# A change to a kernel

A Trainium2 kernel in raw Bass. Each change is traced through the code before it is run; then its result is given, and at the end why.

## The inputs

From the reference program:

~~~python
D_MODEL = 1024
BATCH = 1
SEQ = 512
DEPTH = 2
GRID_W = 64
CTX_LEN = 256
N_MIXERS = 2
NORM_EPS = 1e-6
MLA_HEADS = 8
QK_NOPE = 128
QK_ROPE = 64
V_DIM = 128
Q_LORA = 256
KV_LORA = 128
MLA_WIDTH = MLA_HEADS * V_DIM
MLA_IN_WIDTH = Q_LORA + KV_LORA + QK_ROPE + MLA_WIDTH
ROPE_AXIS_DIM = QK_ROPE // 2
ROPE_THETA = 10000.0
Q_BLOCK = 128
FOURIER_WIDTH = D_MODEL
FOURIER_GROUPS = 8
FOURIER_GROUP_DIM = FOURIER_WIDTH // FOURIER_GROUPS
N_MLA_LAYERS = (DEPTH + 1) // 2
N_FOURIER_LAYERS = DEPTH // 2
ADA_STD = 0.5 * D_MODEL ** -0.5
DEPTH_2 = 1
MOBA_HEADS = 8
MOBA_HEAD_DIM = 64
MOBA_BLOCK = 256
MOBA_TOPK = 3
MOBA_Q_CHUNK = 32
GLA_HEADS = 4
GLA_DK = D_MODEL // 2 // GLA_HEADS
GLA_DV = D_MODEL // GLA_HEADS
GLA_GATE_RANK = 16
GLA_GATE_TAU = 16.0
GLA_CHUNK = 64
T5_BUCKETS = 32
T5_MAX_DIST = 128
D_FF = 4 * D_MODEL
EPS = 1e-6
MOBA_WIDTH = MOBA_HEADS * MOBA_HEAD_DIM
GLA_K_WIDTH = GLA_HEADS * GLA_DK
GLA_V_WIDTH = GLA_HEADS * GLA_DV
D_IN = sum(IN_SPLIT_SIZES)
def setup_inputs(seed=0):
    out = dict(first_inputs(seed))
    for name, value in second_inputs(seed + 1).items():
        if name != "x":
            out[name + "_2"] = value
    return out
def setup_inputs(seed=0):
    import zlib
    import numpy as np
    out = dict(_drawn_inputs(seed))
    spreads = {}
    factors = {'ctx': 7.263,
     'norm_g': 8.0,
     'b_ada': 3.451,
     'mla_g_qa': 8.0,
     'mla_g_kva': 8.0,
     'moba_q_norm_g_2': 8.0,
     'moba_k_norm_g_2': 8.0,
     'gla_gate_bias_2': 4.037,
     'gla_out_norm_g_2': 3.493,
     't5_bias_2': 3.232}
    for name, (base, spread) in spreads.items():
        noise = np.random.default_rng([zlib.crc32(name.encode()), seed]).standard_normal(out[name].shape)
        drawn = base * np.exp(spread * noise) if base else spread * noise
        out[name] = jnp.asarray(drawn.astype(out[name].dtype))
    for name, factor in factors.items():
        out[name] = (out[name] * factor).astype(out[name].dtype)
    return out
~~~

## The kernel

This version passes the check below. Parts that the changes do not touch are left out, as marked.

~~~python
import math
from contextlib import ExitStack
import numpy as np
import concourse.bass as bass
from concourse import mybir
P = 128
T = 512
TC = 256
TK = T + TC
D = 1024
KC = D // P
TT = T // P
EPS = 1e-6
NEG = -1e30
HEADS = 8
# ... lines 16 to 23 left out
MH = 8
MD = 64
BUCKETS = 32
MAX_DIST = 128
TOEP = T + P
GH = 4
DK = 128
DV = 256
RANK = 16
# ... lines 33 to 40 stand in the diff
for _n, _r in VECS:
    ROW[_n] = sum(r for _, r in VECS[:len(ROW)])
NROWS = sum(r for _, r in VECS)
def shape_constants():
    out = {}
    out["identity"] = np.eye(P, dtype=np.float32)
    pick = np.zeros((P, 224), np.float32)
# ... lines 48 to 85 left out
        self.sem, self.base, self.k = sem, 0, 0
# ... lines 87 to 95 left out
def build(nc, d):
# ... lines 97 to 101 left out
    with ctx:
        KB = 1024
        BASE = 16512
        def at(name, kb, shape, dt=f32):
            return nc.alloc_sbuf_tensor_at(name, shape, dt, offset=BASE + int(kb * KB))
        def sem(name):
            return ctx.enter_context(nc.semaphore(name))
        HT = at("residual", 0, [P, KC, T])
        UH = at("u_hi", 16, [P, KC, T], f32r)
        UL = at("u_lo", 32, [P, KC, T], f32r)
        RAW = at("w_raw", 48, [P, 2, KC * P])
        WH = at("w_hi", 56, [P, 4, KC * P], f32r)
        WL = at("w_lo", 72, [P, 4, KC * P], f32r)
        YH = at("y_hi", 88, [P, KC, T], f32r)
        YL = at("y_lo", 104, [P, KC, T], f32r)
        SG = at("gated", 120, [P, KC, T])
# ... lines 118 to 120 left out
        ONES = at("ones", 153, [P, P])
        COLS = at("cols", 153.5, [P, P])
        ADAL = [at(f"ada_lat{n}", 154 + 0.125 * n, [P, 24]) for n in range(2)]
        ADAC = at("ada_ctx", 154.25, [P, 16])
        MULL = [at(f"mul_lat{n}", 154.375 + 0.0625 * n, [P, KC]) for n in range(2)]
        MULC = at("mul_ctx", 154.5, [P, KC])
        CACT = at("c_act", 154.5625, [P, KC, 2])
        RSC = at("row_rstd", 154.6875, [P, 8])
        NMAX = at("neg_max", 154.75, [P, 4])
        PSUM_ = at("prob_sum", 154.8125, [P, 4])
        EPST = at("eps", 154.875, [P, 1])
# ... lines 132 to 136 left out
        SQ = at("squares", 160, [P, 2, T])
        E = at("stage", 164, [P, 2, T])
# ... lines 139 to 186 left out
        LWR = at("low_raw", 176, [P, KC, P])
        LWH, LWL = at("low_hi", 180, [P, KC, P], f32r), at("low_lo", 184, [P, KC, P], f32r)
        GLO = at("g_low", 188, [RANK, T])
        GUP = at("gate_up", 190, [RANK, T])
        MN = at("log_decay", 192, [P, GH, T])
        RST = at("chunk_starts", 202, [P, T])
        BT = at("decay_sum", 96, [P, GH, T])
        GQK = at("gqk", 168, [P, 4, T])
        SALL = at("states", 176, [P, NCH - 1, DV])
        SH, SL = at("states_hi", 183, [P, NCH - 1, DV], f32r), at("states_lo", 190, [P, NCH - 1, DV], f32r)
        KDH, KDL = at("kdec_hi", 197, [P, TT, DK], f32r), at("kdec_lo", 199, [P, TT, DK], f32r)
        AMH, AML = at("attn_hi", 201, [P, T], f32r), at("attn_lo", 203, [P, T], f32r)
# ... lines 199 to 205 stand in the diff
            return PB[:, b * T + o:b * T + o + n]
        def kv_bank(c):
            return bank(4 + 2 * (c % 2) + c // 4, DV, (c // 2) % 2 * DV)
        def f(ap):
            return ap.bitcast(f32)
        raw_full = [sem(f"raw_full{s}") for s in range(2)]
        hi_done = sem("w_hi_done")
        lo_done = sem("w_lo_done")
        tile_done = sem("tile_done")
# ... lines 215 to 249 left out
        o_mm, o_e, o_hi, o_lo = sem("pv_mm"), sem("o_gated"), sem("o_hi"), sem("o_lo")
# ... lines 251 to 267 left out
        M0 = TT * HEADS
        gm_s, bm_e = sem("gate_moba"), sem("branch_moba")
        s_low = sem("low_loaded")
        l_hi, l_lo, l_mm, l_cp, l_up = sem("low_hi_done"), sem("low_lo_done"), sem("low_mm"), sem("low_copied"), sem("gate_up_mm")
        l_abs, l_min, l_ln, b_done = sem("gate_abs"), sem("gate_min"), sem("gate_log"), sem("decay_done")
        g_raw, gv_hi, gv_lo = sem("gqk_copied"), sem("gv_hi_done"), sem("gv_lo_done")
        g_ex, g_e, g_hi, g_lo = sem("exp_done"), sem("qk_decayed"), sem("qk_hi_done"), sem("qk_lo_done")
        kd_d, kd_x, kd_e, kd_t = sem("kdec_exponent"), sem("kdec_exp"), sem("kdec_done"), sem("kdec_turned")
        kd_hi, kd_lo = sem("kdec_hi_done"), sem("kdec_lo_done")
# ... lines 277 to 283 stand in the diff
        toep = nc.dram_tensor("bias_scratch", (MH, P, TOEP), f32)
        OUT = at("out_rows", 16, [P, TT, D])
        block = ctx.enter_context(nc.Block())
        def raw_count(t0, i, j, per=4):
            return 16 * (t0 // 2 + j // 2 + 1) + (0 if i is None else 8 * per * i)
        def tile_no(t0, i, j, per=4):
            return t0 + j if i is None else per * i + (t0 + j)
# ... lines 291 to 300 left out
        def _(sp):
# ... lines 302 to 318 left out
            def load_tile(t0, i, j, src, k, per=4):
                if t0 or j >= 2:
                    sp.wait_ge(lo_done, tile_no(t0 - 1, i, j, per))
                sp.dma_start(RAW[:, j % 2, :].rearrange("p (k n) -> p k n", k=k), src.rearrange("(k p) n -> p k n", p=P))\
                    .then_inc(raw_full[j % 2], 16)
            def load(t0, n, w, c0):
                if n == 1:
                    for j in range(4):
                        load_tile(t0, None, j, w[:, c0 + j * P:c0 + (j + 1) * P], KC)
                else:
                    with sp.Fori(0, n) as i:
                        for j in range(4):
                            load_tile(t0, i, j, w[:, bass.ds(4 * P * i + (c0 + j * P), P)], KC)
# ... lines 332 to 339 left out
            sp.dma_start(toep.ap(), BROW[:].unsqueeze(1).to_broadcast([MH, P, TOEP])).then_inc(bias_out, 16)
# ... lines 341 to 346 left out
            for r in range(8):
                if r >= 2:
                    sp.wait_ge(ada_used, r - 1)
                if r == 3:
                    gate_tile(2)
                    gate_tile(3)
                    sp.wait_ge(tile_done, 4)
# ... lines 354 to 356 left out
            def head_weights(i):
                for j in range(4):
                    sp.wait_ge(lo_done, tile_no(HD - 1, i, j))
# ... lines 360 to 369 left out
            sp.wait_ge(o_lo, HEADS)
# ... lines 371 to 377 left out
            mw, kw, vw = MH * MD, GH * DK, GH * DV
            sp.wait_ge(f_lo, KC)
            sp.wait_ge(bias_out, 16)
            sp.dma_start(BIAS[:], bass.AP(toep, P - 1, [[TOEP - 1, P], [P * TOEP, MH], [1, T]])).then_inc(s_bias, 16)
            load(MV, 1, w, 2 * mw)
            with sp.Fori(0, 2) as i:
                for j in range(4):
                    load_tile(MQ, i, j, w[:, bass.ds(2 * P * i + (mw * (j // 2) + P * (j % 2)), P)], KC, 8)
                for j in range(4):
                    load_tile(MQ + 4, i, j, w[:, bass.ds(4 * P * i + (3 * mw + 2 * kw + vw + RANK + vw + P * j), P)], KC, 8)
            for j in range(4):
                load_tile(BM, None, j, d["w_branch_moba_2"][:, 2 * P * j:2 * P * (j + 1)], 4)
            sp.wait_ge(o_lo, HEADS + MH)
            sp.dma_start(CMASK[:], d["chunk_causal"]).then_inc(s_mask, 16)
            low = 3 * mw + 2 * kw + vw
            sp.dma_start(LWR[:], w[:, low:low + P].rearrange("(k p) n -> p k n", p=P)).then_inc(s_low, 16)
# ... lines 394 to 403 stand in the diff
            def quarter(i):
                for b in range(8):
                    c = slice(D * 3 + P * b, D * 3 + P * (b + 1)) if i is None else bass.ds(D * i + P * b, P)
                    load_tile(FF + 48 * (i is None) + (b // 4) * 4, i, b % 4, d["w_up_2"][:, c], KC, 16)
                for b in range(8):
                    r = slice(D * 3, D * 4) if i is None else bass.ds(D * i, D)
                    load_tile(FF + 48 * (i is None) + 8 + (b // 4) * 4, i, b % 4, d["w_down_2"][r, P * b:P * (b + 1)], KC, 16)
# ... lines 411 to 417 left out
            sp.wait_ge(out_s, 16 * TT)
        @block.gpsimd
        def _(pool):
            def split_lo(t0, i, j, per=4):
                pool.wait_ge(hi_done, tile_no(t0 + 1, i, j, per))
                pool.tensor_tensor(WL[:, j, :], RAW[:, j % 2, :], f(WH[:, j, :]), ALU.subtract).then_inc(lo_done, 1)
# ... lines 424 to 427 left out
            def add_square(n, c, slot):
                pool.wait_ge(norm["sq"], so_far(n, "sq") + c + 1)
                pool.wait_ge(norm["acc"], so_far(n, "acc") + c + 2)
                pool.tensor_tensor(ACC[:], ACC[:], SQ[:, slot, :], ALU.add).then_inc(norm["acc"], 1)
# ... lines 432 to 467 left out
            for j in range(4):
                pool.wait_ge(v_lo, j + 1)
                split_lo(MQ, None, j)
            with pool.Fori(0, 2) as i:
                for j in range(4):
                    split_lo(MQ + 4, i, j, 8)
                pool.wait_ge(q_lo, 4 * i + 4)
                for n in range(2):
                    for dst, src in ((VSH, VH), (VSL, VL)):
                        pool.tensor_copy(dst[:, n, :, :], f(src[:, :, bass.ds(2 * P * i + n * P, P)])).then_inc(vs_done, 1)
                for j in range(4):
                    split_lo(MQ + 8, i, j, 8)
            for j in range(4):
# ... lines 481 to 494 stand in the diff
                    split_lo(BG + 4, i, j)
            pool.wait_ge(norm["rstd"], so_far(2, "rstd") + 1)
            clear_sum(3)
            with pool.Fori(0, 2) as i:
                for j in range(4):
                    c = 4 * i + j
                    add_square(3, c, j % 2)
                    pool.wait_ge(norm["h"], so_far(3, "h") + c + 1)
                    split_lo(WO + 4, i, j)
            def quarter(i):
                t0 = FF + 48 * (i is None)
# ... lines 506 to 514 left out
        def _(act):
            def split_hi(t0, i, j, per=4):
                act.wait_ge(raw_full[j % 2], raw_count(t0, i, j, per))
                act.activation(WH[:, j, :], RAW[:, j % 2, :], ACT.Copy).then_inc(hi_done, 1)
            act.wait_ge(cols_done, 1)
            for n in range(2):
                act.activation(CACT[:, :, n], COLS[:, 8 * n:8 * n + 8], ACT.Silu).then_inc(cact_done, 1)
# ... lines 522 to 527 left out
            for m in range(TC // P):
                act.wait_ge(row_ss, TT + m)
                act.activation(JUNK[:], CTOK[:, m, :], ACT.Square, accum_out=RSC[:, TT + m:TT + m + 1]).then_inc(row_ss, 1)
            act.wait_ge(row_ss, 6)
            act.wait_ge(ones_set, 3)
            act.activation(RSC[:, 0:6], RSC[:, 0:6], ACT.Sqrt, scale=1.0 / D, bias=EPST[:]).then_inc(row_ss, 1)
# ... lines 534 to 541 left out
            for n in range(2 * KC):
                c, lat = n % KC, n < KC
                act.wait_ge(u0_e, n + 1)
                act.activation(UH[:, c, :] if lat else UCH[:, c, :], E[:, n % 2, 0:T if lat else TC], ACT.Copy).then_inc(u0_hi, 1)
            for j in range(4):
                act.wait_ge(tile_done, j + 1)
                if j < 2:
                    act.activation(CQ[:, j, :], bank(j), ACT.Copy).then_inc(a_raw, 1)
                    act.activation(SQ[:, j, :], bank(j), ACT.Square).then_inc(a_sq, 1)
# ... lines 551 to 577 left out
            with act.Fori(0, 2) as i:
# ... lines 579 to 597 left out
                def exps(j, q):
                    n = 16 * i + (4 * j + q)
                    act.wait_ge(s_max, n + 1)
                    act.activation(PA[:, q % 2, :], PB[:, (4 + 2 * (q % 2)) * T:(4 + 2 * (q % 2)) * T + TK], ACT.Exp, scale=MLA_SCALE,
                                   bias=NMAX[:, q % 2:q % 2 + 1], accum_out=PSUM_[:, q % 2:q % 2 + 1]).then_inc(s_exp, 1)
# ... lines 603 to 705 left out
            def u_hi(n):
                for c in range(KC):
                    act.wait_ge(norm["e"], so_far(n, "e") + c + 1)
                    act.activation(UH[:, c, :], E[:, c % 2, :], ACT.Copy).then_inc(norm["hi"], 1)
            u_hi(2)
            for m in range(TT):
                act.wait_ge(tile_done, MV + m + 1)
# ... lines 713 to 715 left out
            with act.Fori(0, 2) as i:
                def gate(j, b):
                    act.wait_ge(tile_done, tile_no(MQ + 5, i, j, 8))
                    act.activation(MX[:, 4 * i + j, :], bank(b), ACT.Copy).then_inc(gm_s, 1)
                    split_hi(MQ + 8, i, j, 8)
                act.wait_ge(o_lo, 4 * i + HEADS)
                for j in range(4):
                    act.wait_ge(tile_done, tile_no(MQ + 1, i, j, 8))
                    if j >= 2:
                        act.wait_ge(q_ss, 4 * i + (j - 1))
                    act.activation(SQ[:, j % 2, :], bank(j), ACT.Square).then_inc(q_sq, 1)
                    split_hi(MQ + 4, i, j, 8)
                act.wait_ge(q_ss, 4 * i + 4)
                act.activation(RROW[:], bank(4), ACT.Sqrt, scale=1.0 / MD, bias=EPST[:]).then_inc(q_rt, 1)
                gate(0, 6)
                for j in range(4):
                    act.wait_ge(q_e, 4 * i + (j + 1))
                    act.activation(QKH[:, j, :], E[:, j % 2, :], ACT.Copy).then_inc(q_hi, 1)
# ... lines 734 to 743 left out
                def output(m):
                    rows = slice(MD * (m % 2), MD * (m % 2 + 1))
                    act.wait_ge(o_mm, 4 * i + (HEADS + m + 1))
                    act.activation(YH[rows, 2 * i + m // 2, :], bank(m % 2)[rows, :], ACT.Copy).then_inc(o_hi, 1)
# ... lines 748 to 758 left out
                    turned(m, 2)
                    if m < 3:
                        exps(m + 1, 1)
                    turned(m, 3)
                    if m % 2 == 0:
                        gate(2 + m // 2, 2 + m // 2)
# ... lines 765 to 777 stand in the diff
                act.activation(BT[:, h, :], bank(h), ACT.Abs, bias=COLS[:, gb + h:gb + h + 1]).then_inc(l_abs, 1)
            act.wait_ge(l_abs, GH)
# ... lines 780 to 829 stand in the diff
                    c = 4 * i + j
                    act.wait_ge(tile_done, tile_no(BG + 1, i, j))
                    split_hi(BG + 4, i, j)
                    act.wait_ge(x_e, c + 1)
                    act.activation(UH[:, c, :], E[:, j % 2, :], ACT.Copy).then_inc(x_hi, 1)
            square_steps(3, WO)
            root(3, 4)
            u_hi(3)
            def quarter(i):
                t0 = FF + 48 * (i is None)
                at8 = lambda k: 24 + k if i is None else 8 * i + k
                for b in range(8):
                    j = b % 4
                    act.wait_ge(tile_done, tile_no(t0 + (b // 4) * 4 + 1, i, j, 16))
                    if b >= 2:
                        act.wait_ge(f_ylo, at8(b - 1))
                    act.activation(E[:, b % 2, :], bank(j), ACT.Relu).then_inc(f_r, 1)
                    split_hi(t0 + (b // 4) * 4 + 4, i, j, 16)
                    act.wait_ge(f_r, at8(b + 1))
                    act.activation(YH[:, b, :], E[:, b % 2, :], ACT.Square).then_inc(f_sq, 1)
                act.wait_ge(f_ylo, at8(8))
                for b in range(8 if i is not None else 4):
                    j = b % 4
                    act.wait_ge(tile_done, tile_no(t0 + 8 + (b // 4) * 4 + 1, i, j, 16))
# ... lines 854 to 861 left out
        def _(v):
            steps = Steps(link_s)
            def link(ins):
                ins.then_inc(link_s, 1)
                steps.k += 1
                v.wait_ge(link_s, steps.now())
            v.memset(ONES[:], 1.0).then_inc(ones_set, 1)
            v.memset(EPST[:], EPS).then_inc(ones_set, 1)
            v.memset(RSC[:], 0.0).then_inc(ones_set, 1)
            v.wait_ge(cols_t, 1)
            v.tensor_copy(COLS[:, 0:NROWS], bank(7, NROWS)).then_inc(cols_done, 1)
# ... lines 873 to 877 left out
            for m in range(TT):
                v.tensor_scalar(XTOK[:, m, :], XTOK[:, m, :], RSC[:, m:m + 1], None, ALU.mult).then_inc(x_scaled, 1)
            for m in range(TC // P):
                v.tensor_scalar(CTOK[:, m, :], CTOK[:, m, :], RSC[:, TT + m:TT + m + 1], None, ALU.mult).then_inc(x_scaled, 1)
            v.wait_ge(bias_mm, 1)
            v.wait_ge(s_t5, 48)
            v.tensor_tensor(BROW[:], PB[0:MH, 4 * T:4 * T + TOEP], MROW[:], ALU.add).then_inc(bias_row, 1)
# ... lines 885 to 892 left out
            for n in range(2 * KC + 1):
                if n < 2 * KC:
                    c, lat = n % KC, n < KC
                    mul, add = (MULL[0], ADAL[0]) if lat else (MULC, ADAC)
# ... lines 897 to 914 left out
            def modulation(r):
# ... lines 916 to 920 left out
                for k in range(1, KC):
                    ins = v.scalar_tensor_tensor(acc, w[:, k, :], CACT[:, k, 0:1], acc, ALU.mult, ALU.add)
# ... lines 923 to 948 left out
            with v.Fori(0, 2) as i:
# ... lines 950 to 965 left out
                def scale(j, q):
# ... lines 967 to 1113 left out
            with v.Fori(0, 2) as i:
# ... lines 1115 to 1117 left out
                def normed(j):
                    v.wait_ge(q_sp, 4 * i + (j + 1))
                    if j >= 2:
                        v.wait_ge(q_lo, 4 * i + (j - 1))
                    v.tensor_scalar(E[:, j % 2, :], bank(j), QGAIN[:] if j < 2 else COLS[:, ROW["k_norm"]:ROW["k_norm"] + 1], None, ALU.mult)\
                        .then_inc(q_g, 1)
                    v.wait_ge(q_g, 4 * i + (j + 1))
                    v.tensor_tensor(E[:, j % 2, :], bank(5 - j % 2), E[:, j % 2, :], ALU.mult).then_inc(q_e, 1)
                def low(j):
                    v.wait_ge(q_hi, 4 * i + (j + 1))
                    v.tensor_tensor(QKL[:, j, :], E[:, j % 2, :], f(QKH[:, j, :]), ALU.subtract).then_inc(q_lo, 1)
# ... lines 1129 to 1141 left out
                def scale(m, q):
# ... lines 1143 to 1145 left out
                    v.tensor_scalar(MP[:, x, 0:w], MP[:, x, 0:w], NMAX[:, x:x + 1], None, ALU.mult).then_inc(s_scaled, 1)
                def turned(m, q):
                    v.wait_ge(t_hi, 16 * i + (M0 + 4 * m + q + 1))
                    s = slice(q * P, (q + 1) * P)
                    v.tensor_tensor(MTL[:, 0:q + 1, s], bank(6 + q % 2, (q + 1) * P).rearrange("p (k n) -> p k n", n=P),
                                    f(MTH[:, 0:q + 1, s]), ALU.subtract).then_inc(t_lo, 1)
                def output(m):
                    rows = slice(MD * (m % 2), MD * (m % 2 + 1))
                    v.wait_ge(o_hi, 4 * i + (HEADS + m + 1))
                    v.tensor_tensor(YL[rows, 2 * i + m // 2, :], bank(m % 2)[rows, :], f(YH[rows, 2 * i + m // 2, :]), ALU.subtract)\
                        .then_inc(o_lo, 1)
# ... lines 1157 to 1159 left out
                for m in range(4):
# ... lines 1161 to 1166 left out
                    scale(m, 2)
                    turned(m, 1)
                    if m < 3:
                        top(m + 1, 0)
                    scale(m, 3)
                    turned(m, 2)
                    if m < 3:
                        top(m + 1, 1)
                        scale(m + 1, 0)
# ... lines 1176 to 1188 stand in the diff
            gb = ROW["gate_bias"]
            for h in range(GH):
                v.wait_ge(l_up, h + 1)
                v.tensor_scalar(MN[:, h, :], bank(h), COLS[:, gb + h:gb + h + 1], 0.0, ALU.add, ALU.min).then_inc(l_min, 1)
            v.wait_ge(l_ln, 1)
            v.wait_ge(l_min, GH)
            link(v.tensor_tensor(MN[:], MN[:], BT[:], ALU.subtract))
            for h in range(GH):
                v.tensor_tensor_scan(BT[:, h, :], RST[:], MN[:, h, :], 0.0, ALU.mult, ALU.add).then_inc(b_done, 1)
# ... lines 1198 to 1222 stand in the diff
                                      CMASK[:].unsqueeze(1).to_broadcast([P, TT, P]),
                                      bank(0).rearrange("p (k n) -> p k n", n=P)).then_inc(am_f, 1)
                    v.wait_ge(am_hi, n + 1)
# ... lines 1226 to 1262 stand in the diff
            steps.leave(2)
            with v.Fori(0, 2) as i:
                for j in range(4):
                    c = 4 * i + j
                    v.wait_ge(tile_done, tile_no(WO + 1, i, j))
                    v.tensor_tensor(HT[:, c, :], bank(j), HT[:, c, :], ALU.add).then_inc(norm["h"], 1)
            u_split(3, ROW["norm2"])
            def quarter(i):
                t0 = FF + 48 * (i is None)
                at8 = lambda k: 24 + k if i is None else 8 * i + k
                for b in range(8):
# ... lines 1274 to 1276 left out
                    v.tensor_tensor(YL[:, b, :], SQ[:, b % 2, :], f(YH[:, b, :]), ALU.subtract).then_inc(f_ylo, 1)
                for b in range(8):
                    v.wait_ge(tile_done, tile_no(t0 + 8 + (b // 4) * 4 + 1, i, b % 4, 16))
                    v.tensor_tensor(HT[:, b, :], bank(b % 4), HT[:, b, :], ALU.add).then_inc(f_h, 1)
# ... lines 1281 to 1286 left out
        def _(pe):
            def three(out, ah, al, bh, bl, first, last):
                pe.matmul(out, ah, bh, start=first, stop=False)
                pe.matmul(out, ah, bl, start=False, stop=False)
                return pe.matmul(out, al, bh, start=False, stop=last)
            def wsl(w, j, k):
                return w[:, j, k * P:(k + 1) * P]
            def product(t, j, xh, xl, n=KC, ready=None, before=0):
                pe.wait_ge(lo_done, t + 1)
                for k in range(n):
                    if ready is not None:
                        pe.wait_ge(ready, before + (k + 1))
                    mm = three(bank(j), wsl(WH, j, k), wsl(WL, j, k), xh[:, k, :], xl[:, k, :], k == 0, k == n - 1)
                mm.then_inc(tile_done, 1)
            def linear(t0, xh, xl, ready=None, before=0):
                with pe.Fori(0, 2) as i:
                    for j in range(4):
                        product(tile_no(t0, i, j), j, xh, xl, ready=ready if j == 0 else None, before=before)
# ... lines 1305 to 1309 left out
            pe.matmul(PB[0:MH, 5 * T:5 * T + P], T5[:], HOT[:, T:TOEP], start=True, stop=True).then_inc(bias_mm, 1)
# ... lines 1311 to 1505 left out
            def rows_product(t0, m, b, ready=None, before=0):
                s = slice(m * P, (m + 1) * P)
                out = bank(b).rearrange("p (a n) -> p a n", n=P)
                for k in range(KC):
                    if ready is not None:
                        pe.wait_ge(ready, before + k + 1)
                    mm = three(out, UH[:, k, s], UL[:, k, s], WH[:, :, k * P:(k + 1) * P], WL[:, :, k * P:(k + 1) * P],
                               k == 0, k == KC - 1)
                mm.then_inc(tile_done, 1)
# ... lines 1515 to 1517 left out
            with pe.Fori(0, 2) as i:
# ... lines 1519 to 1526 left out
                def gate(j, b):
# ... lines 1528 to 1530 left out
                    mm.then_inc(tile_done, 1)
                pe.wait_ge(o_lo, 4 * i + HEADS)
# ... lines 1533 to 1570 left out
                for m in range(4):
# ... lines 1572 to 1577 left out
                    if m < 3:
                        scores(m + 1, 0)
                    turn(m, 2)
                    if m < 3:
                        scores(m + 1, 1)
                    turn(m, 3)
# ... lines 1584 to 1630 stand in the diff
                        rows = slice(CH * (c % 2), CH * (c % 2 + 1))
                        vals = slice(hh * DV, (hh + 1) * DV)
# ... lines 1633 to 1660 stand in the diff
            def quarter(i):
                t0 = FF + 48 * (i is None)
                for b in range(8):
                    product(tile_no(t0 + (b // 4) * 4, i, b % 4, 16), b % 4, UH, UL, ready=norm["lo"] if b == 0 else None, before=so_far(3, "lo"))
                for b in range(8):
                    product(tile_no(t0 + 8 + (b // 4) * 4, i, b % 4, 16), b % 4, YH, YL, ready=f_ylo if b == 0 else None,
# ... lines 1667 to 1707 left out
~~~

## The check

Each version is built for the chip and then run in the instruction-level simulator with its race detector on. The run must end, and the outputs must be finite and agree with the reference within bounds. A version can fail by a data race, a semaphore race, a deadlock, NaN or inf, wrong values, a read of memory that it has not written, or a refusal by the build. The simulator fills memory that was never written with NaN and refuses most reads of bytes that still belong to an earlier tile.

## Change 1, to the kernel above

~~~diff
--- before.py
+++ after.py
@@ -33,8 +33,8 @@
 TAU = 16.0
 CH = 64
 NCH = T // CH
-A0, G1, HD, MO, FG, FZ, FO, MV, MQ, BM, GK, GO, GG, BG, WO, FF = (
-    0, 4, 12, 20, 28, 36, 44, 52, 56, 72, 76, 92, 100, 108, 116, 124)
+A0, G1, HD, MO, FG, FZ, FO, MV, MQ, BM, GK, GG, BG, WO, FF = (
+    0, 4, 12, 20, 28, 36, 44, 52, 56, 72, 76, 100, 108, 116, 124)
 VECS = [("c", 8), ("c_ctx", 8), ("norm_g", 16), ("b_ada", 48), ("final_g", 8), ("norm1", 8), ("norm2", 8),
         ("g_qa", 2), ("g_kva", 1), ("gate_bias", 4), ("out_norm", 2), ("q_norm", 1), ("k_norm", 1)]
 ROW = {}
@@ -199,7 +199,10 @@
         AMF = at("attn", 205, [P, T])
         EB, EN = at("exp_decay", 156, [P, T]), at("exp_growth", 158, [P, T])
         GVH, GVL = at("gv_hi", 88, [P, TT, T], f32r), at("gv_lo", 104, [P, TT, T], f32r)
-        QDH, QDL = at("qdec_hi", 112, [P, T], f32r), at("qdec_lo", 114, [P, T], f32r)
+        QDH = [at("qdec_hi0", 112, [P, T], f32r), at("qdec_hi1", 168, [P, T], f32r)]
+        QDL = [at("qdec_lo0", 114, [P, T], f32r), at("qdec_lo1", 172, [P, T], f32r)]
+        DEC = at("chunk_decay", 154.6875, [P, 2, NCH])
+        GSIG = at("gate_gla_sb", 168, [P, KC, T])
         KIH, KIL = at("kinv_hi", 116, [P, T], f32r), at("kinv_lo", 118, [P, T], f32r)
         PB = ctx.enter_context(nc.psum_tensor("psum", [P, 8 * T], f32))
         def bank(b, n=T, o=0):
@@ -277,7 +280,7 @@
         at_mm, am_f, am_hi, am_lo = sem("attn_mm"), sem("attn_masked"), sem("attn_hi_done"), sem("attn_lo_done")
         kv_mm, st_f, st_hi, st_lo = sem("kv_mm"), sem("states_done"), sem("states_hi_done"), sem("states_lo_done")
         go_mm, go_sq, go_ss, go_rt, on_done = sem("gla_o_mm"), sem("gla_o_sq"), sem("gla_o_sums"), sem("gla_o_sqrt"), sem("gla_o_normed")
-        y_s, y_e, y_hi, y_lo = sem("g_out_silu"), sem("g_out_gated"), sem("gy_hi_done"), sem("gy_lo_done")
+        g_si, y_s, y_e, y_hi, y_lo = sem("g_out_silu"), sem("g_out_copied"), sem("g_out_gated"), sem("gy_hi_done"), sem("gy_lo_done")
         gg_s = sem("gate_gla")
         x_e, x_hi, x_lo = sem("mixed_e"), sem("mixed_hi"), sem("mixed_lo")
         f_r, f_sq, f_ylo, f_h = sem("relu_done"), sem("relu_sq_hi"), sem("relu_sq_lo"), sem("ff_added")
@@ -394,10 +397,11 @@
             sp.dma_start(GUP[:], d["gla_gate_up_2"]).then_inc(s_low, 16)
             with sp.Fori(0, 2) as i:
                 for j in range(4):
-                    load_tile(GK, i, j, w[:, bass.ds(2 * P * i + (3 * mw + kw * (j // 2) + P * (j % 2)), P)], KC, 8)
-                for j in range(4):
-                    load_tile(GK + 4, i, j, w[:, bass.ds(2 * DV * i + (3 * mw + 2 * kw + P * j), P)], KC, 8)
-            load(GO, 2, w, low + RANK)
+                    load_tile(GK, i, j, w[:, bass.ds(2 * P * i + (3 * mw + kw * (j // 2) + P * (j % 2)), P)], KC, 12)
+                for j in range(4):
+                    load_tile(GK + 4, i, j, w[:, bass.ds(2 * DV * i + (3 * mw + 2 * kw + P * j), P)], KC, 12)
+                for j in range(4):
+                    load_tile(GK + 8, i, j, w[:, bass.ds(2 * DV * i + (low + RANK + P * j), P)], KC, 12)
             load(GG, 2, w, low + RANK + vw + D)
             load(BG, 2, d["w_branch_gla_2"], 0)
             load(WO, 2, d["w_out_2"], 0)
@@ -481,14 +485,12 @@
                 pool.wait_ge(bm_e, j + 1)
                 split_lo(GK, None, j)
             with pool.Fori(0, 2) as i:
-                for j in range(4):
-                    split_lo(GK + 4, i, j, 8)
-                for j in range(4):
-                    split_lo(GK + 8, i, j, 8)
-            for t0 in (GO, GG):
-                with pool.Fori(0, 2) as i:
+                for t0 in (GK + 4, GK + 8, GK + 12):
                     for j in range(4):
-                        split_lo(t0 + 4, i, j)
+                        split_lo(t0, i, j, 12)
+            with pool.Fori(0, 2) as i:
+                for j in range(4):
+                    split_lo(GG + 4, i, j)
             with pool.Fori(0, 2) as i:
                 for j in range(4):
                     pool.wait_ge(x_e, 4 * i + (j + 1))
@@ -765,13 +767,14 @@
                 output(3)
             for c in range(KC):
                 act.activation(MX[:, c, :], MX[:, c, :], ACT.Sigmoid).then_inc(gm_s, 1)
+            act.wait_ge(s_low, 32)
+            act.activation(LWH[:], LWR[:], ACT.Copy).then_inc(l_hi, 1)
             for j in range(4):
                 act.wait_ge(tile_done, BM + j + 1)
                 split_hi(GK, None, j)
-            act.wait_ge(s_low, 32)
-            act.activation(LWH[:], LWR[:], ACT.Copy).then_inc(l_hi, 1)
-            act.wait_ge(l_mm, 1)
-            act.activation(GLO[:], bank(4)[0:RANK, :], ACT.Copy).then_inc(l_cp, 1)
+                if j == 1:
+                    act.wait_ge(l_mm, 1)
+                    act.activation(GLO[:], bank(7)[0:RANK, :], ACT.Copy).then_inc(l_cp, 1)
             gb = ROW["gate_bias"]
             for h in range(GH):
                 act.wait_ge(l_min, h + 1)
@@ -780,50 +783,78 @@
             act.activation(BT[:], BT[:], ACT.Exp, scale=-1.0).then_inc(l_abs, 1)
             act.wait_ge(l_abs, GH + 1)
             act.activation(BT[:], BT[:], ACT.Ln, bias=1.0).then_inc(l_ln, 1)
-            act.wait_ge(b_done, GH)
             with act.Fori(0, 2) as i:
                 for j in range(4):
-                    act.wait_ge(tile_done, tile_no(GK + 1, i, j, 8))
+                    act.wait_ge(tile_done, tile_no(GK + 1, i, j, 12))
                     act.activation(GQK[:, j, :], bank(j), ACT.Copy).then_inc(g_raw, 1)
-                    split_hi(GK + 4, i, j, 8)
-                for m in range(TT):
-                    act.wait_ge(tile_done, tile_no(GK + 5, i, m, 8))
-                    act.activation(GVH[:, m, :], bank(4 + m), ACT.Copy).then_inc(gv_hi, 1)
-                for j in range(4):
-                    split_hi(GK + 8, i, j, 8)
-                for hh in range(2):
+                    split_hi(GK + 4, i, j, 12)
+                def decays(hh):
                     n = 2 * i + hh
                     act.activation(EB[:], BT[:, n, :], ACT.Exp, scale=1.0 / TAU).then_inc(g_ex, 1)
                     act.activation(EN[:], BT[:, n, :], ACT.Exp, scale=-1.0 / TAU).then_inc(g_ex, 1)
+                    act.activation(DEC[:, hh, :].unsqueeze(2), BT[:, n, :].rearrange("p (n c) -> p n c", c=CH)[:, :, CH - 1:CH],
+                                   ACT.Exp, scale=1.0 / TAU).then_inc(g_ex, 1)
+                def operands(hh):
+                    n = 2 * i + hh
                     act.wait_ge(g_e, 4 * i + (2 * hh + 1))
-                    act.activation(QDH[:], E[:, 0, :], ACT.Copy).then_inc(g_hi, 1)
+                    act.activation(QDH[hh][:], E[:, 0, :], ACT.Copy).then_inc(g_hi, 1)
                     act.wait_ge(g_e, 4 * i + (2 * hh + 2))
+                    if hh:
+                        act.wait_ge(at_mm, n)
                     act.activation(KIH[:], E[:, 1, :], ACT.Copy).then_inc(g_hi, 1)
                     act.wait_ge(kd_d, n + 1)
                     act.activation(SQ[:, 0, :], SQ[:, 0, :], ACT.Exp, scale=1.0 / TAU).then_inc(kd_x, 1)
+                def attention(hh):
+                    n = 2 * i + hh
                     act.wait_ge(am_f, n + 1)
                     act.activation(AMH[:], AMF[:], ACT.Copy).then_inc(am_hi, 1)
                     act.wait_ge(kd_t, n + 1)
                     act.activation(KDH[:], bank(1).rearrange("p (k n) -> p k n", n=P), ACT.Copy).then_inc(kd_hi, 1)
-                    act.wait_ge(st_f, n + 1)
+                def states(hh):
+                    act.wait_ge(st_f, 2 * i + (hh + 1))
                     act.activation(SH[:], SALL[:], ACT.Copy).then_inc(st_hi, 1)
+                def squares(hh):
                     for x in range(2):
                         act.wait_ge(go_mm, 4 * i + (2 * hh + x + 1))
                         act.activation(SQ[:, x, :], bank(2 + x), ACT.Square).then_inc(go_sq, 1)
+                def out_gate(j, b):
+                    act.wait_ge(tile_done, tile_no(GK + 9, i, j, 12))
+                    act.activation(SG[:, 4 * i + j, :], bank(b), ACT.Copy).then_inc(y_s, 1)
+                    split_hi(GK + 12, i, j, 12)
+                def root_silu(hh):
+                    n = 2 * i + hh
                     act.wait_ge(go_ss, n + 1)
-                    act.activation(E[:, 0, :], bank(0), ACT.Sqrt, scale=1.0 / DV, bias=EPST[:]).then_inc(go_rt, 1)
+                    act.activation(E[:, 0, :], bank(4 if hh else 1), ACT.Sqrt, scale=1.0 / DV, bias=EPST[:]).then_inc(go_rt, 1)
+                    act.activation(SG[:, bass.ds(4 * i + 2 * hh, 2), :], SG[:, bass.ds(4 * i + 2 * hh, 2), :], ACT.Silu).then_inc(g_si, 1)
+                act.wait_ge(b_done, GH)
+                decays(0)
+                operands(0)
+                for m in range(TT):
+                    act.wait_ge(tile_done, tile_no(GK + 5, i, m, 12))
+                    act.activation(GVH[:, m, :], bank(4 + m), ACT.Copy).then_inc(gv_hi, 1)
+                for j in range(4):
+                    split_hi(GK + 8, i, j, 12)
+                attention(0)
+                decays(1)
+                operands(1)
+                out_gate(0, 2)
+                states(0)
+                out_gate(1, 0)
+                attention(1)
+                squares(0)
+                out_gate(2, 0)
+                root_silu(0)
+                states(1)
+                out_gate(3, 0)
+                squares(1)
+                root_silu(1)
+            for c in range(KC):
+                act.wait_ge(y_e, c + 1)
+                act.activation(YH[:, c, :], SG[:, c, :], ACT.Copy).then_inc(y_hi, 1)
             with act.Fori(0, 2) as i:
                 for j in range(4):
-                    c = 4 * i + j
-                    act.wait_ge(tile_done, tile_no(GO + 1, i, j))
-                    act.activation(E[:, j % 2, :], bank(j), ACT.Silu).then_inc(y_s, 1)
-                    split_hi(GO + 4, i, j)
-                    act.wait_ge(y_e, c + 1)
-                    act.activation(YH[:, c, :], SQ[:, j % 2, :], ACT.Copy).then_inc(y_hi, 1)
-            with act.Fori(0, 2) as i:
-                for j in range(4):
                     act.wait_ge(tile_done, tile_no(GG + 1, i, j))
-                    act.activation(SG[:, 4 * i + j, :], bank(j), ACT.Sigmoid).then_inc(gg_s, 1)
+                    act.activation(GSIG[:, 4 * i + j, :], bank(j), ACT.Sigmoid).then_inc(gg_s, 1)
                     split_hi(GG + 4, i, j)
             with act.Fori(0, 2) as i:
                 for j in range(4):
@@ -1176,13 +1207,13 @@
                     turned(m, 3)
                 output(3)
             steps.leave(2)
+            v.wait_ge(l_hi, 1)
+            v.tensor_tensor(LWL[:], LWR[:], f(LWH[:]), ALU.subtract).then_inc(l_lo, 1)
             for j in range(4):
                 v.wait_ge(tile_done, BM + j + 1)
                 v.wait_ge(gm_s, KC + 2 * j + 2)
                 v.tensor_tensor(MX[:, 2 * j, :], MX[:, 2 * j, :], bank(j), ALU.mult)
                 v.tensor_tensor(MX[:, 2 * j + 1, :], MX[:, 2 * j + 1, :], bank(4 + j), ALU.mult).then_inc(bm_e, 1)
-            v.wait_ge(l_hi, 1)
-            v.tensor_tensor(LWL[:], LWR[:], f(LWH[:]), ALU.subtract).then_inc(l_lo, 1)
             link(v.memset(RST[:], 1.0))
             link(v.memset(RST[:].rearrange("p (n c) -> p n c", c=CH)[:, :, 0:1], 0.0))
             v.memset(AMF[:], 0.0).then_inc(on_done, 1)
@@ -1198,25 +1229,23 @@
             v.wait_ge(s_mask, 16)
             with v.Fori(0, 2) as i:
                 steps.loop(i, 2 * 7)
-                for m in range(TT):
-                    v.wait_ge(gv_hi, 4 * i + (m + 1))
-                    v.tensor_tensor(GVL[:, m, :], bank(4 + m), f(GVH[:, m, :]), ALU.subtract).then_inc(gv_lo, 1)
-                for hh in range(2):
+                def operands(hh):
                     n = 2 * i + hh
-                    v.wait_ge(g_raw, 4 * i + 4)
-                    v.wait_ge(g_ex, 4 * i + (2 * hh + 1))
+                    v.wait_ge(g_ex, 6 * i + (3 * hh + 1))
                     v.scalar_tensor_tensor(E[:, 0, :], GQK[:, hh, :], DK ** -0.5, EB[:], ALU.mult, ALU.mult).then_inc(g_e, 1)
-                    v.wait_ge(g_ex, 4 * i + (2 * hh + 2))
+                    v.wait_ge(g_ex, 6 * i + (3 * hh + 2))
                     v.tensor_tensor(E[:, 1, :], GQK[:, 2 + hh, :], EN[:], ALU.mult).then_inc(g_e, 1)
                     b3 = BT[:, n, :].rearrange("p (n c) -> p n c", c=CH)
                     v.tensor_tensor(SQ[:, 0, :].rearrange("p (n c) -> p n c", c=CH), b3[:, :, CH - 1:CH].to_broadcast([P, NCH, CH]), b3,
                                     ALU.subtract).then_inc(kd_d, 1)
                     v.wait_ge(g_hi, 4 * i + (2 * hh + 1))
-                    v.tensor_tensor(QDL[:], E[:, 0, :], f(QDH[:]), ALU.subtract).then_inc(g_lo, 1)
+                    v.tensor_tensor(QDL[hh][:], E[:, 0, :], f(QDH[hh][:]), ALU.subtract).then_inc(g_lo, 1)
                     v.wait_ge(g_hi, 4 * i + (2 * hh + 2))
                     v.tensor_tensor(KIL[:], E[:, 1, :], f(KIH[:]), ALU.subtract).then_inc(g_lo, 1)
                     v.wait_ge(kd_x, n + 1)
                     v.tensor_tensor(SQ[:, 1, :], GQK[:, 2 + hh, :], SQ[:, 0, :], ALU.mult).then_inc(kd_e, 1)
+                def attention(hh):
+                    n = 2 * i + hh
                     v.wait_ge(at_mm, n + 1)
                     v.tensor_copy(DUMMY[:, 0:1], EPST[:])
                     v.copy_predicated(AMF[:].rearrange("p (k n) -> p k n", n=P),
@@ -1226,37 +1255,56 @@
                     v.tensor_tensor(AML[:], AMF[:], f(AMH[:]), ALU.subtract).then_inc(am_lo, 1)
                     v.wait_ge(kd_hi, n + 1)
                     v.tensor_tensor(KDL[:], bank(1).rearrange("p (k n) -> p k n", n=P), f(KDH[:]), ALU.subtract).then_inc(kd_lo, 1)
+                def states(hh):
+                    n = 2 * i + hh
                     v.wait_ge(kv_mm, n + 1)
                     ins = v.tensor_copy(SALL[:, 0, :], kv_bank(0))
                     for c in range(1, NCH - 1):
                         link(ins)
-                        ins = v.scalar_tensor_tensor(SALL[:, c, :], SALL[:, c - 1, :], EB[:, CH * c + CH - 1:CH * c + CH],
-                                                     kv_bank(c), ALU.mult, ALU.add)
+                        ins = v.scalar_tensor_tensor(SALL[:, c, :], SALL[:, c - 1, :], DEC[:, hh, c:c + 1], kv_bank(c), ALU.mult, ALU.add)
                     ins.then_inc(st_f, 1)
-                    v.wait_ge(st_hi, n + 1)
+                def states_lo(hh):
+                    v.wait_ge(st_hi, 2 * i + (hh + 1))
                     v.tensor_tensor(SL[:], SALL[:], f(SH[:]), ALU.subtract).then_inc(st_lo, 1)
+                def normed(hh):
+                    n = 2 * i + hh
                     v.wait_ge(go_rt, n + 1)
                     link(v.reciprocal(E[:, 0, :], E[:, 0, :]))
                     og = ROW["out_norm"]
-                    v.scalar_tensor_tensor(SG[:, 4 * i + 2 * hh, :], bank(2), COLS[:, og:og + 1], E[:, 0, :], ALU.mult, ALU.mult)
-                    v.scalar_tensor_tensor(SG[:, 4 * i + 2 * hh + 1, :], bank(3), COLS[:, og + 1:og + 2], E[:, 0, :], ALU.mult, ALU.mult)\
-                        .then_inc(on_done, 1)
-                    v.wait_ge(on_done, n + 2)
+                    tmp = (E[:, 1, :], EN[:])
+                    for x in range(2):
+                        v.scalar_tensor_tensor(tmp[x], bank(2 + x), COLS[:, og + x:og + x + 1], E[:, 0, :], ALU.mult, ALU.mult).then_inc(on_done, 1)
+                    v.wait_ge(on_done, 4 * i + (2 * hh + 3))
+                    v.wait_ge(g_si, n + 1)
+                    for x in range(2):
+                        c = 4 * i + 2 * hh + x
+                        v.tensor_tensor(SG[:, c, :], SG[:, c, :], tmp[x], ALU.mult).then_inc(y_e, 1)
+                v.wait_ge(g_raw, 4 * i + 4)
+                operands(0)
+                for m in range(TT):
+                    v.wait_ge(gv_hi, 4 * i + (m + 1))
+                    v.tensor_tensor(GVL[:, m, :], bank(4 + m), f(GVH[:, m, :]), ALU.subtract).then_inc(gv_lo, 1)
+                attention(0)
+                operands(1)
+                states(0)
+                states_lo(0)
+                attention(1)
+                states(1)
+                normed(0)
+                states_lo(1)
+                normed(1)
+                v.wait_ge(y_e, 4 * i + 4)
             steps.leave(2)
-            with v.Fori(0, 2) as i:
-                for j in range(4):
-                    c = 4 * i + j
-                    v.wait_ge(y_s, c + 1)
-                    v.tensor_tensor(SQ[:, j % 2, :], E[:, j % 2, :], SG[:, c, :], ALU.mult).then_inc(y_e, 1)
-                    v.wait_ge(y_hi, c + 1)
-                    v.tensor_tensor(YL[:, c, :], SQ[:, j % 2, :], f(YH[:, c, :]), ALU.subtract).then_inc(y_lo, 1)
+            for c in range(KC):
+                v.wait_ge(y_hi, c + 1)
+                v.tensor_tensor(YL[:, c, :], SG[:, c, :], f(YH[:, c, :]), ALU.subtract).then_inc(y_lo, 1)
             with v.Fori(0, 2) as i:
                 steps.loop(i, 4)
                 for j in range(4):
                     c = 4 * i + j
                     v.wait_ge(tile_done, tile_no(BG + 1, i, j))
                     v.wait_ge(gg_s, c + 1)
-                    link(v.tensor_tensor(E[:, j % 2, :], bank(j), SG[:, c, :], ALU.mult))
+                    link(v.tensor_tensor(E[:, j % 2, :], bank(j), GSIG[:, c, :], ALU.mult))
                     v.tensor_tensor(E[:, j % 2, :], E[:, j % 2, :], MX[:, c, :], ALU.add).then_inc(x_e, 1)
                     v.wait_ge(x_hi, c + 1)
                     v.tensor_tensor(UL[:, c, :], E[:, j % 2, :], f(UH[:, c, :]), ALU.subtract).then_inc(x_lo, 1)
@@ -1584,47 +1632,45 @@
                     if m % 2 == 0:
                         gate(2 + m // 2, 2 + m // 2)
                 output(3)
-            for j in range(4):
+            def branch(j):
                 pe.wait_ge(lo_done, BM + j + 1)
-                if j == 0:
-                    pe.wait_ge(o_lo, HEADS + MH)
                 for o in range(2):
                     for k in range(4):
                         s = slice(2 * P * k + P * o, 2 * P * k + P * (o + 1))
                         mm = three(bank(4 * o + j), WH[:, j, s], WL[:, j, s], YH[:, k, :], YL[:, k, :], k == 0, k == 3)
                 mm.then_inc(tile_done, 1)
+            pe.wait_ge(o_lo, HEADS + MH)
+            branch(0)
+            branch(1)
             pe.wait_ge(l_lo, 1)
-            pe.wait_ge(bm_e, 4)
             for k in range(KC):
-                mm = three(bank(4), LWH[:, k, :], LWL[:, k, :], UH[:, k, :], UL[:, k, :], k == 0, k == KC - 1)
+                mm = three(bank(7), LWH[:, k, :], LWL[:, k, :], UH[:, k, :], UL[:, k, :], k == 0, k == KC - 1)
             mm.then_inc(l_mm, 1)
+            branch(2)
             pe.wait_ge(s_low, 32)
             pe.wait_ge(l_cp, 1)
+            branch(3)
             for h in range(GH):
+                pe.wait_ge(bm_e, h + 1)
                 pe.matmul(bank(h), GUP[:, h * DK:(h + 1) * DK], GLO[:], start=True, stop=True).then_inc(l_up, 1)
-            pe.wait_ge(l_min, GH)
-            pe.wait_ge(l_ln, 1)
+            pe.wait_ge(l_abs, GH)
             with pe.Fori(0, 2) as i:
-                pe.wait_ge(on_done, 2 * i + 1)
-                for j in range(4):
-                    product(tile_no(GK, i, j, 8), j, UH, UL)
-                pe.wait_ge(lo_done, tile_no(GK + 8, i, 0, 8))
-                for m in range(TT):
-                    rows_product(GK + 4, m, 4 + m)
-                for hh in range(2):
+                def attention(hh):
                     n = 2 * i + hh
-                    pe.wait_ge(g_lo, 4 * i + (2 * hh + 2))
-                    if hh == 1:
-                        pe.wait_ge(go_rt, n)
-                    for k in range(TT):
-                        s = slice(k * P, (k + 1) * P)
-                        mm = three(bank(0, P, k * P), KIH[:, s], KIL[:, s], QDH[:, s], QDL[:, s], True, True)
-                    mm.then_inc(at_mm, 1)
+                    if hh == 0:
+                        pe.wait_ge(g_lo, 4 * i + 2)
                     pe.wait_ge(kd_e, n + 1)
                     for k in range(TT):
                         mm = pe.transpose(bank(1, P, k * P), SQ[:, 1, k * P:(k + 1) * P], IDENT[:])
                     mm.then_inc(kd_t, 1)
-                    pe.wait_ge(kd_lo, n + 1)
+                    if hh:
+                        pe.wait_ge(y_s, 4 * i + 2)
+                    for k in range(TT):
+                        s = slice(k * P, (k + 1) * P)
+                        mm = three(bank(0, P, k * P), KIH[:, s], KIL[:, s], QDH[hh][:, s], QDL[hh][:, s], True, True)
+                    mm.then_inc(at_mm, 1)
+                def kv(hh):
+                    pe.wait_ge(kd_lo, 2 * i + (hh + 1))
                     if hh == 0:
                         pe.wait_ge(gv_lo, 4 * i + 4)
                     for c in range(NCH - 1):
@@ -1633,28 +1679,64 @@
                         mm = three(kv_bank(c), KDH[rows, c // 2, :], KDL[rows, c // 2, :],
                                    GVH[rows, c // 2, vals], GVL[rows, c // 2, vals], True, True)
                     mm.then_inc(kv_mm, 1)
+                def inside(hh):
+                    n = 2 * i + hh
                     pe.wait_ge(am_lo, n + 1)
-                    if hh == 1:
-                        pe.wait_ge(on_done, n + 1)
+                    if hh:
+                        pe.wait_ge(on_done, 4 * i + 3)
+                    else:
+                        pe.wait_ge(y_s, 4 * i + 1)
                     for x in range(2):
                         for k in range(TT):
                             vals = slice(hh * DV + x * P, hh * DV + (x + 1) * P)
                             s = slice(k * P, (k + 1) * P)
                             three(bank(2 + x, P, k * P), GVH[:, k, vals], GVL[:, k, vals], AMH[:, s], AML[:, s], k == 0, False)
-                    pe.wait_ge(st_lo, n + 1)
+                def across(hh):
+                    pe.wait_ge(st_lo, 2 * i + (hh + 1))
                     for x in range(2):
                         for c in range(1, NCH):
                             s, vals = slice(c * CH, (c + 1) * CH), slice(x * P, (x + 1) * P)
-                            mm = three(bank(2 + x, CH, c * CH), SH[:, c - 1, vals], SL[:, c - 1, vals], QDH[:, s], QDL[:, s],
+                            mm = three(bank(2 + x, CH, c * CH), SH[:, c - 1, vals], SL[:, c - 1, vals], QDH[hh][:, s], QDL[hh][:, s],
                                        False, c == NCH - 1)
                         mm.then_inc(go_mm, 1)
+                def sums_out(hh):
                     for x in range(2):
                         pe.wait_ge(go_sq, 4 * i + (2 * hh + x + 1))
-                        mm = pe.matmul(bank(0), ONES[:], SQ[:, x, :], start=x == 0, stop=x == 1)
+                        mm = pe.matmul(bank(4 if hh else 1), ONES[:], SQ[:, x, :], start=x == 0, stop=x == 1)
                     mm.then_inc(go_ss, 1)
-            pe.wait_ge(on_done, GH + 1)
-            linear(GO, UH, UL)
-            linear(GG, UH, UL)
+                def out_gate(j, b):
+                    pe.wait_ge(lo_done, tile_no(GK + 9, i, j, 12))
+                    if j == 3:
+                        pe.wait_ge(y_s, 4 * i + 3)
+                    for k in range(KC):
+                        mm = three(bank(b), wsl(WH, j, k), wsl(WL, j, k), UH[:, k, :], UL[:, k, :], k == 0, k == KC - 1)
+                    mm.then_inc(tile_done, 1)
+                for j in range(4):
+                    if j == 2:
+                        pe.wait_ge(on_done, 4 * i + 1)
+                    product(tile_no(GK, i, j, 12), j, UH, UL)
+                pe.wait_ge(lo_done, tile_no(GK + 8, i, 0, 12))
+                for m in range(TT):
+                    rows_product(GK + 4, m, 4 + m)
+                attention(0)
+                out_gate(0, 2)
+                kv(0)
+                inside(0)
+                out_gate(1, 0)
+                attention(1)
+                across(0)
+                kv(1)
+                out_gate(2, 0)
+                sums_out(0)
+                out_gate(3, 0)
+                inside(1)
+                across(1)
+                sums_out(1)
+            with pe.Fori(0, 2) as i:
+                for j in range(4):
+                    if j == 2:
+                        pe.wait_ge(on_done, 2 * GH + 1)
+                    product(tile_no(GG, i, j), j, UH, UL)
             linear(BG, YH, YL, ready=y_lo)
             linear(WO, UH, UL, ready=x_lo)
             sums(3, 4)
~~~

### Trace

1. The hunks in order.
- Constants: GO is dropped; GK=76 spans 24 tiles, GG=100.
- Buffers: QDH/QDL become pairs, the second at 168 and 172 over GQK. DEC is at 154.6875 and GSIG at 168–184.
- Semaphores: `g_si` is added and y_s is renamed.
- Sync and Pool: GK runs with per=12.
- ACT: LWH moves earlier, GLO comes from bank 7, and the GLA loop is cut into helpers. SG takes the raw gate, then Silu; the YH loop is flat.
- Vector: LWL moves earlier and helpers are reordered. DEC replaces EB in the states; E[:,1] and EN become temporaries.
- PE: branch and low-rank are interleaved, and gate-up follows. Out-gate tiles use banks 2,0,0,0, and sums use banks 1 and 4.

2. Tile counts. `raw_count` with per=12 adds 96 per trip, six tiles per slot times 16. Trip 0 of GK+12 is tile 88, the first of trip 1; trip 1 is tile 100 = GG. PE finishes tiles in the order 0–3, 4–7, 8–11, matching `tile_no(GK + 9, i, j, 12)`. WH[:,j] is rewritten in `out_gate` only after its own tile_done. The counts agree. Five semaphore names meet five calls.

3. Low-rank section. Could ACT's early `wait_ge(s_low, 32)` hang? Sync issues those DMAs after o_lo and the BM loads, whose splits ACT finished in the MoBA loop. No GK tile is needed, and 32 is the full count of both DMAs.
PE writes bank 7 after branch(1); ACT copies it at j==1; PE waits `l_cp` before branch(3) rewrites bank 7. ACT's j=2 wait needs only branch(2), issued before that wait.
Gate-up into bank h waits bm_e h+1. The GK products wait `l_abs` 4, and each Abs waited l_min, so both readers of banks 0–3 are done.

4. PSUM in one trip.
- Bank 2: out_gate(0) is copied before inside(0) by y_s 4i+1.
- Bank 0: vector's read of attention(0) precedes am_lo, on which inside(0) waits before out_gate(1). attention(1) waits y_s 4i+2. out_gate(2) follows kv(1), whose kd_lo follows the masked copy. out_gate(3) waits y_s 4i+3.
- Bank 1: the transpose is read before kd_lo(1), awaited by kv(1), ahead of sums_out(0).
- Bank 4: the states read it before st_lo, awaited by across(1), ahead of sums_out(1).
- Banks 2 and 3: inside(1) waits on_done 4i+3, which is the memset's 1, plus 4 per earlier trip, plus 2.
- Trip 1: j=2 waits on_done 5, after both normed(1) reads. Bank 0 was copied before squares(1), on which sums_out(1) waited.
No conflict is found.

5. Is there a wait cycle in trip 0? Vector operands(0) needs g_ex and g_hi, which ACT gives before the GVH copies. PE attention(0) then releases vector's and ACT's attention(0). operands(1) needs at_mm 1, already given. kv(0) gives kv_mm, states(0) gives st_f, and ACT out_gate(1) gives y_s 2 for PE attention(1). go_mm, go_ss, go_rt and on_done 3 follow in turn for inside(1). Vector runs states(1) and normed(0) before states_lo(1), and ACT's states(1) needs only st_f. The chain ends.

6. Aliases. QDH[1] covers GQK[:,0]: ACT writes it after g_e 4i+3, behind vector's hh=0 read. QDL[1] covers GQK[:,2], read by vector earlier. Trip 1's GQK copies wait tile_done of products that PE issues after across(1); the Trainium skill's TensorE page says matmuls complete in program order, so QDH[1] has been read.
KIH for hh=1 waits at_mm 2i+1. AMH for hh=1 is behind tile_done GK+10, issued after inside(0). SH for hh=1 is behind go_mm of across(0).
DEC is 64 bytes, ending at 154.75. DEC[:,0] is complete when operands(1) passes g_ex 6i+4; DEC[:,1] by kd_x. Whether RSC beneath it is read later is not shown. GSIG, YH and YL begin after PE's last reads.
SG: Silu follows go_ss, which follows go_sq from ACT squares issued after the copies. ScalarE is strict FIFO, and y_s and go_sq are engine-attached updates, so the copies are complete.

7. SQ and E. squares(0) overwrites SQ after across(0), behind attention(1)'s transposes. root_silu(0) writes E[:,0] after go_ss, behind kd_e(2) and hence vector's last read. normed(0) writes E[:,1] after g_hi 4 was awaited. These close.

8. EN is now written by vector too: `tmp = (E[:, 1, :], EN[:])`. Within a trip, normed(0) writes it after operands(1) has read ACT's decays(1), so the first handover is ordered.
Across trips, what holds ACT's next `act.activation(EN[:], BT[:, n, :], ACT.Exp, scale=-1.0 / TAU)` behind the last reader? That reader is normed(1) at trip 0, x=1: `v.tensor_tensor(SG[:, c, :], SG[:, c, :], tmp[x], ALU.mult).then_inc(y_e, 1)`, raising y_e to 4.

9. ACT after root_silu(1) of trip 0 waits, in order:
- tile_done 89 to 92, GK trip 1;
- raw_full for the splits;
- b_done 4, met long ago.
It then writes EB and EN. PE behind those tile_done waits lo_done and, at j=2, `on_done` 5. on_done 5 is raised by the second scalar_tensor_tensor, which writes EN; the multiply reading EN comes afterwards. Pool waits only hi_done there, and Sync only lo_done.
`g_si` points from ACT to vector. `v.wait_ge(y_e, 4 * i + 4)` is on vector itself and holds nothing on ACT. ACT first waits on y_e after the loop.
So vector's read of EN and ACT's write of it are not ordered.

10. Could another wait supply the order by transitivity? Vector's next increments (g_e, kd_d) are awaited only after ACT's decays(0). No PE, Pool or Sync wait ahead of ACT's decays(0) in trip 1 lies downstream of y_e 4. Two full products separate the accesses in time, so the value is probably right, but that is duration and not a dependency. EB escapes: vector's last read precedes g_e 4i+3, already awaited by ACT. E[:,1] escapes: its next writer is vector, which has itself waited `y_e` 4i+4.

11. Weighing. Counts, banks, aliases and progress close. What remains is the write-after-read on EN between trips 0 and 1, at 158–160 KiB, a missing edge on every schedule. A detector that follows semaphore order should report it; one that needs overlap in time could let it through. The forecast is a data race on EN.

Verdict before the run: it fails with a data race (chance of passing: 27 in 100).

### Result

The version failed with a data race.

~~~text
RaceCondition: Single-core race (core 0)
WRITE(exp_growth_170) without proper synchronization with prior op READ(exp_growth_170) which is DVE instruction #762, but this WRITE is only synchronized with DVE instructions through #760.
Prior Instruction I-5323 : DVE TensorTensor out=[dt.float32@gated_57_set:R[DVE_tmp_5328][[4096, 128], [1, 512]]] in=[dt.float32@gated_57_set:R[DVE_tmp_5328][[4096, 128], [1, 512]], dt.float32@exp_growth_170_set:[[512, 128], [1, 512]]] op=AluOpType.mult  update:S[g_out_gated]++1
Current Instruction I-2875 : ACT Activation out=[dt.float32@exp_growth_170_set:[[512, 128], [1, 512]]] in=[dt.float32@decay_sum_159_set:R[Activation_tmp_2872][[2048, 128], [1, 512]], 0, -0.0625, 0] func=ActivationFunctionType.Exp  update:S[exp_done]++1
~~~

## Trying a fix

Steps 8 and 9 found this fault. READ #762 is normed(1)'s x=1 multiply in trip 0, and the WRITE is trip 1's EN activation in decays(0). The bound #760 fits the scalar_tensor_tensor raising on_done to 5. ACT needs its own wait on y_e.

~~~diff
--- before.py
+++ after.py
@@ -849,4 +849,5 @@
                 squares(1)
                 root_silu(1)
+                act.wait_ge(y_e, 4 * i + 4)
             for c in range(KC):
                 act.wait_ge(y_e, c + 1)
~~~

Each trip adds exactly four to y_e, so at the end of trip 0 ACT waits for the multiply that reads EN. That multiply needs only g_si and on_done, both already supplied or on their way, so no cycle forms. Later y_e increments follow the counted ones on the same engine. E, SQ, the banks, GSIG and YH recount as ordered. The remaining risk is a later fault in the unprinted lines or the final flat loops. Chance of passing: 86 in 100.

The patched version passed the check.

The patched version passed the simulator's check (not run on a chip), so the missing order is supplied; this cures the fault. Trip 1's GQK copies and splits now wait too, giving up their overlap with Vector's last multiplies. `act.wait_ge(y_e, 4 * i)` before `decays(0)` would hold less, untested.

## Why change 1 failed

The deciding rule, that the write must be synchronized with the prior read, comes from the message. The Trainium skill's architecture page calls unsynchronised concurrent access to the same memory a real hazard. Before the change Vector only read EN, for the product that raises g_e, and ACT waited on that count before rewriting it. Harm on a chip is unclear: two products separate the accesses (not run).

The trace in hindsight. The forecast of a data race on EN was right, and steps 8 and 9 decided it and hold. Recounted: tiles 88 and 100, waits 89 to 92, on_done 1+4=5, y_e 4, DEC 64 bytes.

Step 11's doubt whether the detector needs overlap in time is settled: it reported the missing order. Step 6's doubt about RSC under DEC rested on left-out lines; the patched version keeps DEC there, so the simulator accepts it. The trace named no second fault, and the patched version met none.

To carry over. When a buffer that one engine fills each loop trip is borrowed as another engine's temporary, trace the next trip's first write back to the temporary's last read: a semaphore raised when the temporary is written does not cover a later read.
